# A change to a kernel

A Trainium2 kernel in raw Bass. Each change is traced through the code before it is run; then its result is given, and at the end why.

## The inputs

From the reference program:

~~~python
D_MODEL = 1024
BATCH = 1
SEQ = 128
DEPTH = 2
DEC_BATCH = 1
DEC_SEQ = 256
PAST_LEN = 128
GRID_W = 64
N_EVEN = (DEPTH + 1) // 2
N_ODD = DEPTH // 2
EPS = 1e-6
GLA_HEADS = 4
GLA_DK = 64
GLA_DV = 128
GLA_LOWRANK = 16
GLA_GATE_TEMP = 16.0
GLA_CHUNK = 64
ATT_HEADS = 8
ATT_KV_HEADS = 2
ATT_GROUP = ATT_HEADS // ATT_KV_HEADS
ATT_HD = 64
WINDOW = 128
ATT_BLOCK = 128
ROPE_BASE = 10000.0
ROPE_AXIS_DIMS = ATT_HD // 2
NEG = -1e30
IN_WIDTHS = (GLA_HEADS * GLA_DK, GLA_HEADS * GLA_DK, GLA_HEADS * GLA_DV, GLA_HEADS * GLA_DV,
             ATT_HEADS * ATT_HD, ATT_KV_HEADS * ATT_HD, ATT_KV_HEADS * ATT_HD, 2 * GLA_LOWRANK)
IN_WIDTH = sum(IN_WIDTHS)
IN_SPLITS = tuple(int(v) for v in np.cumsum(IN_WIDTHS)[:-1])
MIX_WIDTH = GLA_HEADS * GLA_DV + ATT_HEADS * ATT_HD
RWKV_HEAD = 64
RWKV_HEADS = D_MODEL // RWKV_HEAD
W_LORA = 64
A_LORA = 64
G_LORA = 128
RWKV_LN_EPS = 64e-5
N_GROUPS = 4
EXP_PER_GROUP = 4
N_EXPERTS = N_GROUPS * EXP_PER_GROUP
TOP_K = 2
~~~

The reference program's inputs, by name, type and shape:

~~~text
x_prompt: float32 [1, 128, 1024]
x_sample: float32 [1, 256, 1024]
c: float32 [1, 1024]
cache_attn_k: float32 [1, 1, 128, 2, 64]
cache_attn_v: float32 [1, 1, 128, 2, 64]
state_gla: float32 [1, 1, 2, 4, 64, 128]
state_rwkv: float32 [1, 1, 2, 16, 64, 64]
c_ctx: float32 [1024]
ada_w: float32 [2, 1024, 6144]
ada_b: float32 [2, 6144]
norm_mix: float32 [2, 1024]
norm_ffn: float32 [2, 1024]
norm_out: float32 [1024]
ev_w_in: float32 [1, 1024, 2336]
ev_w_out: float32 [1, 1024, 1024]
gla_dec_w: float32 [1, 2, 16, 256]
gla_dec_b: float32 [1, 2, 256]
gla_norm: float32 [1, 128]
att_sink: float32 [1, 8]
rw_mu: float32 [1, 6, 1024]
rw_wr: float32 [1, 1024, 1024]
rw_wk: float32 [1, 1024, 1024]
rw_wv: float32 [1, 1024, 1024]
rw_wo: float32 [1, 1024, 1024]
rw_w0: float32 [1, 2, 1024]
rw_w1: float32 [1, 2, 1024, 64]
rw_w2: float32 [1, 2, 64, 1024]
rw_a0: float32 [1, 2, 1024]
rw_a1: float32 [1, 2, 1024, 64]
rw_a2: float32 [1, 2, 64, 1024]
rw_g1: float32 [1, 1024, 128]
rw_g2: float32 [1, 128, 1024]
rw_kk: float32 [1, 1024]
rw_ka: float32 [1, 1024]
rw_rk: float32 [1, 16, 64]
rw_lnx_w: float32 [1, 1024]
rw_lnx_b: float32 [1, 1024]
moe_w_grp: float32 [2, 1024, 4]
moe_b_grp: float32 [2, 4]
moe_w_exp: float32 [2, 1024, 16]
moe_b_exp: float32 [2, 16]
moe_w_gate: float32 [2, 16, 1024, 512]
moe_w_up: float32 [2, 16, 1024, 512]
moe_w_down: float32 [2, 16, 512, 1024]
~~~

## The kernel

This version passes the check below. Parts that the changes do not touch are left out, as marked.

~~~python
from contextlib import ExitStack
import numpy as np
import concourse.bass as bass
from concourse import mybir
F32 = mybir.dt.float32
I32 = mybir.dt.int32
ALU = mybir.AluOpType
ACT = mybir.ActivationFunctionType
AX = mybir.AxisListType.X
P = 128
D = 1024
KC = D // P
# ... lines 13 to 25 left out
NE, NG, EPG, FE = 16, 4, 4, 512
CAP = 96
SLOTS = 2 * T
# ... lines 29 to 34 left out
N_MOE = NE * 6
# ... lines 36 to 58 left out
C_ONES = C_ID + P
# ... lines 60 to 74 left out
def constants():
# ... lines 76 to 82 left out
    def put(at, m):
        c[:64, at:at + CH] = m
        c[64:, at:at + CH] = m
# ... lines 86 to 89 left out
    for n, s in enumerate(LEVELS):
# ... lines 91 to 121 left out
def router_constants():
    c = np.zeros((P, SLOTS + P), np.float32)
    c[:, :SLOTS] = np.arange(SLOTS)
    c[:, SLOTS:] = np.arange(P)[:, None] < np.arange(P)[None, :]
    return c
class Order:
    def __init__(self, eng, sem, past=None):
        self.eng, self.sem, self.past, self.n, self.at = eng, sem, past, 0, 0
# ... lines 130 to 132 left out
    def inc(self, ins):
        ins.then_inc(self.sem, 1)
        self.n += 1
    def wait(self):
        self.eng.wait_ge(self.sem, self.at + self.n)
        if self.past is not None:
            self.eng.sem_inc(self.past, 1)
    def enter(self, i, per):
        self.start, self.per = self.n, per
        self.at = i * per
    def leave(self, turns):
        assert self.n - self.start == self.per, self.n - self.start
        self.n = self.start + self.per * turns
        self.at = 0
def build(nc, xT, cst, rcst, vec, sinkr, ckT, cv, zgla, zrwkv, wrt, brt, dec2, wa2, wstream,
# ... lines 148 to 151 left out
    def sem(name):
        return ctx.enter_context(nc.semaphore(name))
    with ctx:
        ring = sb("ring", RING * TILE)
        XT_ = sb("XT", KC * T)
        HT_ = sb("HT", KC * T)
        C = sb("consts", C_N)
# ... lines 159 to 162 left out
        A = sb("arena", 30880)
        ps = ctx.enter_context(nc.psum_tensor("ps", [P, 8 * 512], F32))
        XT = XT_[:, :].rearrange("p (k t) -> p k t", k=KC)
        HT = HT_[:, :].rearrange("p (k t) -> p k t", k=KC)
# ... lines 167 to 169 left out
        ones = C[:, C_ONES:C_ONES + P]
        heads = C[:, C_HEADS:C_HEADS + P]
        def bank(b, cols=T, at=0):
            return ps[:, b * 512 + at:b * 512 + at + cols]
        def area(at, words, **dims):
            v = A[:, at:at + words]
# ... lines 176 to 179 left out
        w_in = [sem(f"weight_tile_in_slot{i}") for i in range(RING)]
        w_used = sem("weight_tiles_used")
        out_sem = sem("outputs_written")
        n_out = [0]
        issued = [0]
        def stream(sp, end):
            n = issued[0]
            while n < end:
                if n >= RING and n + RING <= end:
                    turns = (end - n) // RING
                    with sp.Fori(0, turns) as i:
                        for j in range(RING):
                            m = n + j
                            sp.wait_ge(w_used, i * RING + (m - RING + 1))
                            sp.dma_start(ring[:, m % RING * TILE:(m % RING + 1) * TILE],
                                         wstream[bass.ds(i * RING + m, 1)].rearrange("a p n -> (a p) n")
# ... lines 196 to 198 left out
                if n >= RING:
                    sp.wait_ge(w_used, n - RING + 1)
                sp.dma_start(ring[:, n % RING * TILE:(n % RING + 1) * TILE], wstream[n]).then_inc(w_in[n % RING], 16)
                n += 1
            issued[0] = n
        def tile_in(pe, n, i=0):
            pe.wait_ge(w_in[n % RING], i * 16 + 16 * (n // RING + 1))
        def tile(n, **dims):
            names = " ".join(dims)
            return ring[:, n % RING * TILE:(n % RING + 1) * TILE].rearrange(f"p ({names}) -> p {names}", **dims)
        def linear(pe, at, chunks, rhs, ready, freed, rhs_wait=None, last_of=2, first=0):
            if rhs_wait is not None:
                pe.wait_ge(*rhs_wait)
            for m in chunks:
                n = at + m // 2
                if m % 2 == 0:
                    tile_in(pe, n)
                if m - first >= 8:
                    pe.wait_ge(freed, m - 7)
                w = tile(n, k=KC, c=256)
                for k in range(KC):
                    mm = pe.matmul(bank(m % 8), w[:, k, m % 2 * P:m % 2 * P + P], rhs[:, k, :],
                                   start=k == 0, stop=k == KC - 1)
                mm.then_inc(ready, 1)
                if m % 2 == 1:
                    pe.wait_ge(ready, m + 1)
                    pe.sem_inc(w_used, 1)
        s_small, s_state = sem("small_inputs_in"), sem("x_in")
        s_cond, s_ada, s_ada_ev = sem("cond_silu_ready"), sem("ada_products_ready"), sem("ada_chunks_stored")
        s_dve, s_act, s_pool = sem("dve_order"), sem("act_order"), sem("pool_order")
        dve_o, act_o = Order(nc.vector, s_dve), Order(nc.scalar, s_act)
        SC = area(0, 2 * KC, k=KC, c=2)
        ROWS = area(2 * KC, N_ADA * 256)
        with nc.Block() as block:
            @block.sync
            def _(sp):
                stream(sp, AT_IN + RING)
            @block.scalar
            def _(act):
                act.dma_start(V[:, :], vec).then_inc(s_small, 16)
                act.dma_start(C[:, :], cst).then_inc(s_small, 16)
                act.dma_start(SINK[:, :], sinkr.partition_broadcast(P)).then_inc(s_small, 16)
                act.dma_start(XT_[:, :], xT).then_inc(s_state, 16)
                act.wait_ge(s_small, 48)
                act.activation(SC, V[:, V_COND:V_COND + 2 * KC].rearrange("p (k c) -> p k c", c=2),
                               ACT.Silu).then_inc(s_cond, 1)
                act.wait_ge(s_state, 16)
                with act.Fori(0, N_ADA // RING) as i:
                    for b in range(RING // 2):
                        act.wait_ge(w_used, i * RING + (2 * b + 2))
                        act.activation(ROWS[0:2, bass.ds(i * (RING * 256) + b * 512, 512)], bank(b, 512)[0:2],
                                       ACT.Copy).then_inc(s_ada_ev, 1)
            @block.tensor
            def _(pe):
                pe.wait_ge(s_cond, 1)
                with pe.Fori(0, N_ADA // RING) as i:
                    for j in range(RING):
                        if j % 2 == 0:
                            pe.wait_ge(s_ada_ev, i * (RING // 2) + (j // 2 + 1))
                        tile_in(pe, j, i)
                        w = tile(j, k=KC, c=256)
                        for k in range(KC):
                            mm = pe.matmul(bank(j // 2, 256, j % 2 * 256)[0:2], SC[:, k, :], w[:, k, :],
                                           start=k == 0, stop=k == KC - 1)
                        mm.then_inc(w_used, 1)
                pe.wait_ge(s_ada_ev, N_ADA // 2 + RING // 2)
                for m in range(2 * MC):
                    mm = pe.transpose(bank(4, 2, 2 * m), ROWS[0:2, P * m:P * m + P], ident[0:2, 0:2])
                mm.then_inc(s_ada, 1)
            @block.vector
            def _(dve):
                dve.wait_ge(s_small, 48)
                dve.sem_inc(s_ada_ev, RING // 2)
                dve.wait_ge(s_ada, 1)
                b = V[:, V_ADA_B:V_ADA_B + 2 * MC].unsqueeze(2).broadcast_to([P, 2 * MC, 2])
                dve_o(dve.tensor_tensor(MOD[:, :].rearrange("p (m c) -> p m c", c=2),
                                        bank(4, 4 * MC).rearrange("p (m c) -> p m c", c=2), b, ALU.add))
                for l in range(2):
                    for w, vn in ((0, V_NMIX), (1, V_NFFN)):
                        nw = V[:, vn + l * KC:vn + (l + 1) * KC].unsqueeze(2).broadcast_to([P, KC, 2])
# ... lines 279 to 284 stand in the diff
        def norm_block(l, w, end, save=None):
            n = norms[0]
            norms[0] += 1
            RS, VAR = area(0, T), area(T, T)
            with nc.Block() as block:
                @block.sync
                def _(sp):
# ... lines 292 to 298 stand in the diff
                        act.wait_ge(s_xn, n * KC + k + 1)
                        if l is None:
                            act_o(act.activation(HT[:, k, :], HT[:, k, :], ACT.Copy,
                                                 scale=V[:, V_NOUT + k:V_NOUT + k + 1]))
                            continue
                        for c, a, b in STREAMS:
                            act_o.inc(act.activation(HT[:, k, a:b], HT[:, k, a:b], ACT.Identity,
                                                     bias=mod[:, l, 3 * w, k, c:c + 1],
                                                     scale=gain[:, l, w, k, c:c + 1]))
                    act_o.wait()
                    if l is None:
                        act.dma_start(yT, HT_[:, :]).then_inc(out_sem, 16)
                        n_out[0] += 16
# ... lines 312 to 323 stand in the diff
                    dve_o(dve.reciprocal(RS, VAR))
                    for k in range(KC):
                        dve.tensor_tensor(HT[:, k, :], XT[:, k, :], RS, ALU.mult).then_inc(s_xn, 1)
        norm_block(0, 0, AT_IN + RING)
        a_ = [0]
        def take(words):
            a_[0] += words
            return a_[0] - words
        QG = area(take(2 * T), 2 * T, c=2, t=T)
        KG = area(take(2 * T), 2 * T, c=2, t=T)
        GVT = area(take(4 * T), 4 * T, h=4, t=T)
        SG = area(take(4 * T), 4 * T, h=4, t=T)
        at_aq = take(8 * T)
        AQK = area(at_aq, 8 * T, h=8, t=T)
        AK = area(take(2 * T), 2 * T, h=2, t=T)
        AVT = area(take(T), T)
        LRT = area(take(T), T)
        VR = area(take(T), T, a=3, d=P)
        GVR = area(take(2 * NCH * GV), 2 * NCH * GV, r=2, n=NCH, v=GV)
        LD = area(take(4 * T), 4 * T, r=2, d=2, t=T)
        CK = area(take(2 * P), 2 * P, h=2, t=P)
        CV = area(take(P), P, h=2, e=HD)
        DEC = area(take(4 * P), 4 * P)
        at_tmp = a_[0]
        OT = HT
        s_in, s_in_ev, s_side = sem("projection_ready"), sem("projection_stored"), sem("side_inputs_in")
        with nc.Block() as block:
            @block.sync
            def _(sp):
                sp.dma_start(CK[0:HD], ckT).then_inc(s_side, 16)
                sp.dma_start(CV, cv).then_inc(s_side, 16)
                sp.dma_start(DEC[0:2 * LR, :], dec2).then_inc(s_side, 16)
                stream(sp, AT_OUT + N_OUT)
                sp.wait_ge(s_side, 48)
            @block.tensor
            def _(pe):
                linear(pe, AT_IN, range(18), HT, s_in, s_in_ev)
                tile_in(pe, AT_IN + 9)
                pe.wait_ge(s_in_ev, 11)
                w = tile(AT_IN + 9, k=KC, c=256)
                for k in range(KC):
                    mm = pe.matmul(bank(2)[0:2 * LR, :], w[:, k, 0:2 * LR], HT[:, k, :], start=k == 0, stop=k == KC - 1)
                mm.then_inc(s_in, 1)
                pe.wait_ge(s_in, 19)
                pe.sem_inc(w_used, 1)
            @block.scalar
            def _(act):
                for m in range(19):
                    act.wait_ge(s_in, m + 1)
                    o = bank(m % 8)
                    if m < 2:
                        last = act.activation(QG[:, m, :], o, ACT.Copy, scale=HD ** -0.5)
                    elif m < 4:
                        last = act.activation(KG[:, m - 2, :], o, ACT.Copy)
                    elif m < 8:
                        last = act.activation(GVT[:, m - 4, :], o, ACT.Copy)
                    elif m < 12:
                        last = act.activation(SG[:, m - 8, :], o, ACT.Silu)
                    elif m < 16:
                        h = 2 * (m - 12)
                        act.activation(AQK[0:HD, h, :], o[0:HD], ACT.Copy, scale=HD ** -0.5)
                        last = act.activation(AQK[0:HD, h + 1, :], o[HD:P], ACT.Copy, scale=HD ** -0.5)
                    elif m == 16:
                        act.activation(AK[0:HD, 0, :], o[0:HD], ACT.Copy)
                        last = act.activation(AK[0:HD, 1, :], o[HD:P], ACT.Copy)
                    elif m == 17:
                        last = act.activation(AVT, o, ACT.Copy)
                    else:
                        last = act.activation(LRT[0:2 * LR, :], o[0:2 * LR], ACT.Copy)
                    last.then_inc(s_in_ev, 1)
        ROT = area(at_tmp, 10 * LAT, h=10, t=LAT)
        Z_ = area(at_tmp + 10 * LAT, 4 * T, r=2, d=2, t=T)
        E_ = area(at_tmp + 10 * LAT + 4 * T, 4 * T, r=2, d=2, t=T)
        assert at_tmp + 10 * LAT + 8 * T <= 30880
        s_rows, s_ldp, s_rope, s_free = sem("value_rows_ready"), sem("decay_products_ready"), sem("rotated_ready"), sem("rope_banks_read")
        s_z, s_l = sem("decay_argument_ready"), sem("decay_log_ready")
        with nc.Block() as block:
            @block.scalar
            def _(act):
# ... lines 403 to 479 left out
        s_sc, s_scr, s_nm, s_p, s_pn = (sem("scores_ready"), sem("scores_read"), sem("row_max_ready"), sem("probs_ready"),
                                        sem("probs_normalised"))
        s_pt, s_ptc, s_ao, s_aoc = sem("probs_turned"), sem("turned_probs_stored"), sem("attention_ready"), sem("attention_stored")
        with nc.Block() as block:
# ... lines 484 to 486 left out
            def _(pe):
# ... lines 488 to 506 left out
                def mix(u):
# ... lines 508 to 515 left out
                    for a, v in enumerate(vs):
# ... lines 517 to 600 left out
        def lanes_at(s):
            return [(a, d, n[s]) for a, (d, n) in enumerate(LANES) if s < len(n)]
        s_tot, s_b, s_e, s_qk, s_am, s_ams, s_zin = (
            sem("gla_totals_ready"), sem("gla_cumulated_ready"), sem("gla_exps_ready"), sem("gla_operands_ready"),
            sem("gla_matrices_ready"), sem("gla_matrices_stored"), sem("gla_state_in"))
        s_go, s_gz, s_goc, s_gzc = (sem("gla_chunk_ready"), sem("gla_state_products_ready"), sem("gla_chunk_stored"),
                                    sem("gla_state_updated"))
# ... lines 608 to 728 left out
        s_go2, s_gsq, s_gss, s_gv, s_gsd = (sem("gla_sum_ready"), sem("gla_squares_ready"), sem("gla_square_sums_ready"),
                                            sem("gla_variance_ready"), sem("gla_std_ready"))
        O4 = area(at_aq, 4 * T)
        SQ4 = area(at_aq + 4 * T, 4 * T)
        with nc.Block() as block:
# ... lines 734 to 749 left out
            def _(act):
                act.wait_ge(s_go2, 1)
                act.activation(SQ4, O4, ACT.Square).then_inc(s_gsq, 1)
# ... lines 753 to 755 left out
            def _(pe):
                pe.wait_ge(s_gsq, 1)
                for h in range(4):
                    mm = pe.matmul(bank(h), ones, SQ4[:, T * h:T * h + T], start=True, stop=True)
                mm.then_inc(s_gss, 1)
        def out_block(l, at, src, end, name):
            s_o, s_oc = sem(name + "_ready"), sem(name + "_added")
            with nc.Block() as block:
# ... lines 764 to 767 left out
                def _(pe):
                    linear(pe, at, range(8), src, s_o, s_oc)
                @block.vector
                def _(dve):
                    for m in range(KC):
                        dve.wait_ge(s_o, m + 1)
                        for c, a, b in STREAMS:
                            last = dve.scalar_tensor_tensor(out=XT[:, m, a:b], in0=bank(m)[:, a:b],
                                                            scalar=mod[:, l, 2, m, c:c + 1], in1=XT[:, m, a:b],
# ... lines 777 to 779 left out
        def moe_block(l, at, end):
# ... lines 781 to 788 left out
            MK = area(r0 + 432, 3 * NE, a=3, e=NE)
            SLOT = area(r0 + 480, 3 * NE, a=3, e=NE)
            CNT = area(r0 + 531, 1)
            CNTI = A[:, r0 + 532:r0 + 533].bitcast(I32)
            OFF = area(r0 + 533, NE)
            OFFI = A[:, r0 + 549:r0 + 549 + NE].bitcast(I32)
            ONE = area(r0 + 565, 3 * NE, a=3, e=NE)
            S12 = area(r0 + 613, 6, x=2, a=3)
            RC = area(r0 + 619, SLOTS + P)
            b0 = r0 + 619 + SLOTS + P
            IOTA, BEFORE = RC[:, 0:SLOTS], RC[:, SLOTS:SLOTS + P]
            s_rw, s_lg, s_m, s_ex, s_mk, s_rk, s_gu, s_silu, s_hid, s_dn, s_acc, s_ord = (sem(tag + n) for n in (
# ... lines 801 to 804 left out
            with nc.Block() as block:
# ... lines 806 to 812 left out
                def _(pe):
                    pe.wait_ge(s_rw, 48)
                    for a in range(3):
                        for k in range(KC):
                            mm = pe.matmul(bank(0, 20, 20 * a), HT[:, k, P * a:P * a + P], WR[:, k, :],
# ... lines 818 to 820 left out
                    for a in range(3):
                        for b in range(a + 1):
                            pe.matmul(bank(1, NE, NE * a), ones if b < a else BEFORE, MK[:, b], start=b == 0, stop=b == a)
                    for b in range(3):
                        mm = pe.matmul(bank(1, NE, NE * 3), ones, MK[:, b], start=b == 0, stop=b == 2)
# ... lines 826 to 836 left out
                def _(dve):
# ... lines 838 to 864 left out
                    dve_o(dve.tensor_scalar(RW[:, :, 40:41], RW[:, :, 50:51], -1.0, None, ALU.mult))
                    dve.sem_inc(s_m, 1)
                    dve_o(dve.tensor_tensor(sel2, F1, F2, ALU.add))
                    mk4 = MK.rearrange("p a (g j) -> p a g j", g=NG)
                    dve_o(dve.tensor_tensor(mk4, gb, sel2.unsqueeze(2).broadcast_to([P, 3, NG, EPG]), ALU.mult))
                    dve.sem_inc(s_mk, 1)
                    chosen = (RW[:, :, 56:60], RW[:, :, 60:64])
                    for f, kept in zip((F1, F2), chosen):
                        dve_o.inc(dve.tensor_copy(kept, f))
                    dve.wait_ge(s_ex, 1)
                    x1, den = RW[:, :, 49:50], RW[:, :, 53:54]
                    dve_o(dve.tensor_scalar(den, x1, 1.0, None, ALU.add))
                    dve_o(dve.tensor_tensor(den, den, RW[:, :, 48:49], ALU.mult))
                    dve_o(dve.reciprocal(RW[:, :, 54:55], den))
                    dve_o(dve.tensor_tensor(RW[:, :, 55:56], RW[:, :, 54:55], x1, ALU.mult))
                    dve_o(dve.tensor_tensor(F1, F1, RW[:, :, 54:55].broadcast_to([P, 3, 4]), ALU.mult))
                    dve_o(dve.tensor_tensor(F2, F2, RW[:, :, 55:56].broadcast_to([P, 3, 4]), ALU.mult))
                    dve_o(dve.tensor_tensor(F1, F1, F2, ALU.add))
                    dve_o(dve.tensor_tensor(by_group, gb, F1.unsqueeze(2).broadcast_to([P, 3, NG, EPG]), ALU.mult))
                    dve.wait_ge(s_rk, 1)
                    totals = bank(1, NE, NE * 3)
                    dve_o(dve.tensor_reduce(CNT, totals, AX, ALU.max))
                    dve_o(dve.tensor_copy(CNTI, CNT))
                    dve_o(dve.tensor_tensor_scan(OFF, C[:, C_ONES:C_ONES + NE], totals, 0.0, ALU.mult, ALU.add))
                    dve_o(dve.tensor_tensor(OFF, OFF, totals, ALU.subtract))
                    dve_o.inc(dve.tensor_copy(OFFI, OFF))
                    dve_o(dve.tensor_tensor(SLOT, bank(1, 3 * NE).rearrange("p (a e) -> p a e", a=3),
                                            OFF.unsqueeze(1).broadcast_to([P, 3, NE]), ALU.add))
                    for x, kept in enumerate(chosen):
                        one4 = ONE.rearrange("p a (g j) -> p a g j", g=NG)
                        dve_o(dve.tensor_tensor(one4, gb, kept.unsqueeze(2).broadcast_to([P, 3, NG, EPG]), ALU.mult))
                        dve_o(dve.tensor_tensor(ONE, ONE, SLOT, ALU.mult))
                        dve_o(dve.tensor_reduce(S12[:, x, :].unsqueeze(2), ONE, AX, ALU.add))
            TOK = area(b0, KC * (SLOTS + CAP), k=KC, s=SLOTS + CAP)
            o1 = b0 + KC * (SLOTS + CAP)
            OUTT = area(o1, KC * (SLOTS + CAP), k=KC, s=SLOTS + CAP)
            o2 = o1 + KC * (SLOTS + CAP)
            HR = area(o2, 3 * D, a=3, d=D)
            SEL = area(o2 + 3 * D, 3 * SLOTS, a=3, s=SLOTS)
            SELG = area(o2 + 3 * D + 3 * SLOTS, 3 * SLOTS, a=3, s=SLOTS)
            NST = SLOTS // P
            OUTR = area(o2, NST * D, s=NST, d=D)
            o3 = o2 + 3 * D + 6 * SLOTS
            SGT = area(o3, NST * T, s=NST, t=T)
            HIDG = area(o3 + NST * T, 4 * CAP, f=4, s=CAP)
            SLG = area(o3 + NST * T + 4 * CAP, 2 * CAP, b=2, s=CAP)
            assert o3 + NST * T + 6 * CAP <= 30880 and NST * D <= 3 * D + 6 * SLOTS
            GB = area(b0, NE * T, e=NE, t=T)
            HID = area(b0 + NE * T, 4 * T, f=4, t=T)
            SL = area(b0 + (NE + 4) * T, 2 * T, b=2, t=T)
            GT = area(b0 + (NE + 6) * T, T)
            s_hr, s_sl, s_ga, s_hg, s_tr, s_sgt, s_tr2, s_ou, s_ous = (sem(tag + n) for n in (
                "token_rows_stored", "slots_ready", "gather_ready", "gather_stored", "turned_ready",
                "turned_gates_stored", "turned_outputs_stored", "expert_out_ready", "expert_out_stored"))
            with nc.Block() as block:
                @block.sync
                def _(sp):
                    stream(sp, end)
                def gathered_pe(pe):
                    for j in range(6):
                        for i in range(4):
                            k = 4 * (j % 2) + i
                            mm = pe.transpose(bank(j, P, P * i), HT[:, k, P * (j // 2):P * (j // 2) + P], ident)
                        if j % 2:
                            mm.then_inc(s_ga, 1)
                    pe.wait_ge(s_hr, 3)
                    pe.wait_ge(s_sl, 1)
                    for g in range(2 * KC):
                        if g >= 8:
                            pe.wait_ge(s_hg, g - 7)
                        for a in range(3):
                            mm = pe.matmul(bank(g % 8), HR[:, a, P * (g // 2):P * (g // 2) + P],
                                           SEL[:, a, T * (g % 2):T * (g % 2) + T], start=a == 0, stop=a == 2)
                        mm.then_inc(s_ga, 1)
                    pe.wait_ge(s_sl, 2)
                    for s in range(NST):
                        pe.wait_ge(s_hg, 9 + s)
                        for a in range(3):
                            mm = pe.transpose(bank(s, P, P * a), SELG[:, a, P * s:P * s + P], ident)
# ... lines 944 to 978 stand in the diff
                            pe.wait_ge(s_tr2, g - 7)
                        for i in range(4):
                            k = 4 * (g % 2) + i
                            mm = pe.transpose(bank(g % 8, P, P * i), OUTT[:, k, P * (g // 2):P * (g // 2) + P], ident)
                        mm.then_inc(s_tr, 1)
                    pe.wait_ge(s_tr2, 2 * NST)
                    for m in range(KC):
                        for s in range(NST):
                            mm = pe.matmul(bank(m), OUTR[:, s, P * m:P * m + P], SGT[:, s, :], start=s == 0, stop=s == NST - 1)
                        mm.then_inc(s_dn, 1)
                def gathered_act(act):
                    for a in range(3):
                        act.wait_ge(s_ga, a + 1)
                        act.activation(HR[:, a, :], ps[:, 1024 * a:1024 * a + 1024], ACT.Copy).then_inc(s_hr, 1)
                    for g in range(2 * KC):
                        act.wait_ge(s_ga, 4 + g)
                        act.activation(TOK[:, g // 2, T * (g % 2):T * (g % 2) + T], bank(g % 8), ACT.Copy).then_inc(s_hg, 1)
                    for s in range(NST):
                        act.wait_ge(s_tr, s + 1)
                        act.activation(SGT[:, s, :], bank(s), ACT.Copy).then_inc(s_sgt, 1)
                    with act.Fori(0, NE) as e:
                        for f in range(4):
# ... lines 1001 to 1006 stand in the diff
                                       ACT.Copy).then_inc(s_tr2, 1)
                def gathered_dve(dve):
                    order = Order(dve, s_ord)
                    def choose(out, gates):
                        for x in range(2):
                            for a in range(3):
                                if x == 0:
                                    last = dve.tensor_scalar(out[:, a, :], IOTA, S12[:, 0, a:a + 1],
                                                             RW[:, a, 54:55] if gates else 1.0, ALU.is_equal, ALU.mult)
                                else:
                                    tmp = GTMP[:, a, :]
                                    order(dve.tensor_scalar(tmp, IOTA, S12[:, 1, a:a + 1],
                                                            RW[:, a, 55:56] if gates else 1.0, ALU.is_equal, ALU.mult))
                                    last = dve.tensor_tensor(out[:, a, :], out[:, a, :], tmp, ALU.add)
                                order.inc(last)
                        order.wait()
                        dve.sem_inc(s_sl, 1)
                    GTMP = OUTT[:, 0:3, 0:SLOTS]
                    choose(SEL, False)
                    order.inc(dve.memset(TOK[:, :, SLOTS:SLOTS + CAP], 0.0))
                    choose(SELG, True)
                    dve.sem_inc(s_hid, 2)
                    dve.sem_inc(s_ous, 2)
                    with dve.Fori(0, NE) as e:
                        first = dve.value_load(OFFI[0:1, bass.ds(e, 1)], min_val=0, max_val=SLOTS)
                        for f in range(4):
                            dve.wait_ge(s_silu, e * 4 + (f + 1))
                            dve.tensor_tensor(HIDG[:, f, :], SLG[:, f % 2, :], bank(f % 2, CAP, CAP),
# ... lines 1035 to 1040 stand in the diff
                    for m in range(KC):
                        dve.wait_ge(s_dn, m + 1)
                        for c, a, b in STREAMS:
                            order.inc(dve.scalar_tensor_tensor(out=XT[:, m, a:b], in0=bank(m)[:, a:b],
                                                               scalar=mod[:, l, 5, m, c:c + 1], in1=XT[:, m, a:b],
                                                               op0=ALU.mult, op1=ALU.add))
                    order.wait()
                def general_pe(pe):
                    for a in range(3):
                        mm = pe.transpose(bank(1, P, P * a)[0:NE], GATES[:, a, :], ident)
                    mm.then_inc(s_tr, 1)
                    pe.wait_ge(s_sgt, 1)
                    for e in range(NE):
                        if e >= 4:
                            pe.wait_ge(s_hg, e - 3)
                        pe.matmul(bank(4 + e % 4), ident[0:NE, e:e + 1].broadcast_to([NE, P]), GT[0:NE, :],
                                  start=True, stop=True).then_inc(s_ga, 1)
                    pe.wait_ge(s_hg, NE)
                    with pe.Fori(0, NE) as e:
                        for f in range(4):
                            pe.wait_ge(s_hid, e * 4 + (f + 1))
                            for w in range(2):
                                n = at + 2 * (f // 2) + w
                                if f % 2 == 0:
                                    tile_in(pe, n, e)
                                wt = tile(n, k=KC, c=256)
                                for k in range(KC):
                                    mm = pe.matmul(bank(2 * (f % 2) + w), wt[:, k, f % 2 * P:f % 2 * P + P], HT[:, k, :],
                                                   start=k == 0, stop=k == KC - 1)
                            mm.then_inc(s_gu, 1)
                            if f % 2 == 1:
                                pe.wait_ge(s_gu, e * 4 + (f + 1))
                                pe.sem_inc(w_used, 2)
                        pe.wait_ge(s_hid, e * 4 + 6)
                        for m in range(8):
                            n = at + 4 + m // 4
                            if m % 4 == 0:
                                tile_in(pe, n, e)
                            pe.wait_ge(s_acc, e * 8 + (m + 1))
                            wt = tile(n, f=4, c=512)
                            for f in range(4):
                                mm = pe.matmul(bank(4 + m % 4), wt[:, f, m % 4 * P:m % 4 * P + P], HID[:, f, :],
                                               start=f == 0, stop=f == 3)
                            mm.then_inc(s_dn, 1)
                            if m % 4 == 3:
                                pe.wait_ge(s_dn, e * 8 + (m + 1))
                                pe.sem_inc(w_used, 1)
                def general_act(act):
                    act.wait_ge(s_tr, 1)
                    act.activation(GT[0:NE, :], bank(1)[0:NE], ACT.Copy).then_inc(s_sgt, 1)
                    for e in range(NE):
                        act.wait_ge(s_ga, e + 1)
                        act.activation(GB[:, e, :], bank(4 + e % 4), ACT.Copy).then_inc(s_hg, 1)
                    with act.Fori(0, NE) as e:
                        for f in range(4):
                            act.wait_ge(s_gu, e * 4 + (f + 1))
                            act.wait_ge(s_hid, e * 4 + (f + 1))
                            act.activation(SL[:, f % 2, :], bank(2 * (f % 2)), ACT.Silu).then_inc(s_silu, 1)
                def general_dve(dve):
                    order = Order(dve, s_ord)
                    dve.sem_inc(s_hid, 2)
                    dve.sem_inc(s_acc, 4)
                    dve.wait_ge(s_hg, NE)
                    with dve.Fori(0, NE) as e:
                        order.enter(e, 4)
                        for f in range(4):
                            dve.wait_ge(s_silu, e * 4 + (f + 1))
                            order(dve.tensor_tensor(SL[:, f % 2, :], SL[:, f % 2, :], bank(2 * (f % 2) + 1), ALU.mult))
                            dve.tensor_tensor(HID[:, f, :], SL[:, f % 2, :],
                                              GB[:, bass.ds(e, 1), :].rearrange("p a t -> p (a t)"),
                                              ALU.mult).then_inc(s_hid, 1)
                        order.leave(NE)
                        for m in range(8):
                            dve.wait_ge(s_dn, e * 8 + (m + 1))
                            dve.wait_ge(s_acc, e * 8 + (m + 1))
                            dve.tensor_tensor(ACC[:, m, :], ACC[:, m, :], bank(4 + m % 4), ALU.add).then_inc(s_acc, 1)
                    dve.wait_ge(s_acc, 4 + 8 * NE)
                    for m in range(KC):
                        for c, a, b in STREAMS:
                            order.inc(dve.scalar_tensor_tensor(out=XT[:, m, a:b], in0=ACC[:, m, a:b],
                                                               scalar=mod[:, l, 5, m, c:c + 1], in1=XT[:, m, a:b],
                                                               op0=ALU.mult, op1=ALU.add))
                    order.wait()
                def by_load(eng, gathered, general):
                    most = eng.value_load(CNTI[0:1, 0:1])
                    with eng.If(most < CAP + 1):
# ... lines 1127 to 1151 left out
        s_xx, s_xm, s_pj, s_pjc, s_wa = (sem("shift_ready"), sem("mixed_input_ready"), sem("rwkv_product_ready"),
                                         sem("rwkv_product_stored"), sem("second_factors_in"))
        with nc.Block() as block:
# ... lines 1155 to 1161 left out
            def _(dve):
                for _, a, b in STREAMS:
                    dve_o.inc(dve.tensor_tensor(XX[:, :, a + 1:b - 1], HT[:, :, a:b - 2], HT[:, :, a + 2:b], ALU.add))
                    dve_o.inc(dve.tensor_copy(XX[:, :, a:a + 1], HT[:, :, a + 1:a + 2]))
                    dve_o.inc(dve.tensor_copy(XX[:, :, b - 1:b], HT[:, :, b - 2:b - 1]))
                dve_o.wait()
                dve_o(dve.scalar_tensor_tensor(out=XX.rearrange("p k t -> p (k t)"), in0=XX.rearrange("p k t -> p (k t)"),
                                               scalar=0.5, in1=HT_[:, :], op0=ALU.mult, op1=ALU.subtract))
                done = (0, 0, 8, 16, 24, 26)
                for x, mu in enumerate(MIX):
                    if x >= 2:
                        dve.wait_ge(s_pj, done[x])
                    for k in range(KC):
                        last = dve.scalar_tensor_tensor(out=XM[x % 2][:, k, :], in0=XX[:, k, :],
                                                        scalar=V[:, V_MU + KC * mu + k:V_MU + KC * mu + k + 1],
                                                        in1=HT[:, k, :], op0=ALU.mult, op1=ALU.add)
# ... lines 1178 to 1181 left out
            def _(pe):
# ... lines 1183 to 1185 left out
                tile_in(pe, AT_LORA)
# ... lines 1187 to 1197 left out
                pe.sem_inc(w_used, 1)
                tile_in(pe, AT_GATE)
# ... lines 1200 to 1210 left out
                pe.sem_inc(w_used, 1)
# ... lines 1212 to 1265 left out
        (s_ic, s_si, s_lo, s_sg, s_ldr, s_cum, s_ksq, s_kss, s_kr, s_krr, s_cu, s_ex2, s_op, s_ma, s_ms, s_bon, s_rt, s_rst, s_cc, s_inv,
         s_ll, s_ls, s_lr, s_rh, s_rhs, s_so, s_sos, s_st, s_out, s_os, s_zu, s_osum, s_mean, s_osq, s_var2, s_vs, s_or, s_pd,
         s_po) = (
            sem("rw_" + name) for name in (
# ... lines 1270 to 1277 left out
        s_past = sem("rw_products_past_a_wait")
        pool_o = Order(nc.gpsimd, s_pool, sem("rw_pool_past_a_wait"))
# ... lines 1280 to 1285 left out
        def msk(at):
            return C[:, at:at + 2 * CH].rearrange("p (d i) -> p d i", d=2).unsqueeze(2).broadcast_to([P, 2, NCH, CH])
        def msk1(at, d):
            return C[:, at + d * CH:at + d * CH + CH].unsqueeze(1).broadcast_to([P, NCH, CH])
        def each_pair(eng, core, prep):
            prep(eng, 0)
            with eng.Fori(0, KC - 1) as c:
# ... lines 1293 to 1295 left out
        with nc.Block() as block:
            @block.sync
            def _(sp):
                sp.sem_inc(s_po, 16)
                with sp.Fori(0, KC) as c:
                    sp.wait_ge(s_pd, c + 1)
                    for g, h in enumerate(halves):
                        sp.dma_start(ZV[h, g, 0:2], zrwkv[bass.ds(c, 1)].rearrange("r p d v -> (r p) d v")[h]
                                     ).then_inc(s_si, 16)
                    sp.wait_ge(s_zu, c * 3 + 2)
                    sp.dma_start(rwkv_out[bass.ds(c, 1)].rearrange("r p d v -> (r p) d v"), ZF).then_inc(s_po, 16)
                sp.wait_ge(s_po, 16 * KC + 16)
            def prep_act(act, j):
                for x, src in enumerate((RT, KT, VT)):
                    act.activation(RKV[:, x, :], src[:, bass.ds(j, 1), :].rearrange("p a t -> p (a t)"), ACT.Copy)
                act.activation(W2C, WA2[:, :, bass.ds(j, 1), :].rearrange("p d a c -> p d (a c)"), ACT.Copy)
                act.activation(PV, V[:, bass.ds(j * PAIR_VECS + V_PAIR, PAIR_VECS)], ACT.Copy).then_inc(s_ic, 1)
# ... lines 1313 to 1396 left out
            def core_act(act, c, prep):
                act.wait_ge(s_pd, c + 1)
                for x, b in enumerate((0, 3, 5)):
                    act.wait_ge(s_rt, c * 3 + (x + 1))
                    for g, h in enumerate(halves):
# ... lines 1402 to 1410 left out
                for g, h in enumerate(halves):
# ... lines 1412 to 1420 left out
            def core_dve(dve, c, prep):
                v_ = RKV[:, 2, :]
                for g, h in enumerate(halves):
# ... lines 1424 to 1441 left out
                for n, (v, bk, cm) in enumerate(((AB, 2, C_STRICT), (None, 6, None), (M1F, 4, C_INCL), (RM, 6, C_INCL))):
# ... lines 1443 to 1479 left out
                for s in range(4):
# ... lines 1481 to 1486 left out
                    if s < 3:
                        more = len(lanes_at(s + 1))
                        for g, h in enumerate(halves):
# ... lines 1490 to 1502 left out
                    for g, h in enumerate(halves):
# ... lines 1504 to 1532 left out
                dve.tensor_tensor(OT[:, bass.ds(c, 1), :].rearrange("p a t -> p (a t)"), OD[:, 0],
                                  GG[:, bass.ds(c, 1), :].rearrange("p a t -> p (a t)"), ALU.mult).then_inc(s_pd, 1)
            def core_pe(pe, c, prep):
# ... lines 1536 to 1538 left out
                def each(bk, left, right, some=chunks, swap=0, wide=CH):
                    for d, n in some:
                        for g, h in enumerate(halves):
# ... lines 1542 to 1548 left out
                def turned(v, order, bk):
                    for x, n in enumerate(order):
# ... lines 1551 to 1594 left out
                for s in range(4):
                    ln = [(g, h, FIRST[s] + a, a, d, n) for g, h in enumerate(halves) for a, d, n in lanes_at(s)]
# ... lines 1597 to 1627 left out
            def _(pool):
                prep_pool(pool, 0)
                with pool.Fori(0, KC - 1) as c:
# ... lines 1631 to 1634 left out
            def _(dve):
# ... lines 1636 to 1640 left out
                with dve.Fori(0, KC - 1) as c:
# ... lines 1642 to 1660 left out
def lay_out(i):
# ... lines 1662 to 1702 left out
    for l, at in ((0, AT_MOE0), (1, AT_MOE1)):
        for e in range(NE):
            t = at + 6 * e
# ... lines 1706 to 1708 left out
    for n, name in enumerate(("rw_wr", "rw_wk", "rw_wv")):
# ... lines 1710 to 1733 left out
~~~

## The check

Each version is built for the chip and then run in the instruction-level simulator with its race detector on. The run must end, and the outputs must be finite and agree with the reference within bounds. A version can fail by a data race, a semaphore race, a deadlock, NaN or inf, wrong values, a read of memory that it has not written, or a refusal by the build. The simulator fills memory that was never written with NaN and refuses most reads of bytes that still belong to an earlier tile. The race detector takes semaphore waits and drains, with what follows from them, as order. Queue order serves between TensorE's matmuls and transposes, except in the row-tile case below; on another engine it does not order a compute instruction's write after an earlier compute instruction's read, whatever the distance. It also counts as data races, when nothing orders them, two engines on one PSUM bank and 32-partition quadrant, reads included; two matmuls from different row tiles of one tiling mode into one bank and quadrant; and two Pool instructions in which different Q7 cores both read or both write the same 16 partitions, the cores being counted from each operand's start partition. A wait on an engine's compute instruction covers its earlier compute instructions. Most reads of SBUF or PSUM bytes last written under another tensor's name are refused, padding included.

## Change 1, to the kernel above

~~~diff
--- before.py
+++ after.py
@@ -279,6 +279,7 @@
                         last = dve.scalar_tensor_tensor(out=gain[:, l, w], in0=mod[:, l, 3 * w + 1], scalar=1.0,
                                                         in1=nw, op0=ALU.add, op1=ALU.mult)
                         dve_o(last)
+        s_sqs = sem("squares_of_chunks_added")
         s_sq, s_ss, s_var, s_sd, s_rs, s_xn = (sem("squares_ready"), sem("square_sums_ready"), sem("variance_ready"),
                                                sem("std_ready"), sem("rstd_ready"), sem("normalised_ready"))
         norms = [0]
@@ -292,7 +293,8 @@
                     stream(sp, end)
                 @block.scalar
                 def _(act):
-                    act.activation(HT_[:, :], XT_[:, :], ACT.Square).then_inc(s_sq, 1)
+                    for k in range(KC):
+                        act.activation(HT[:, k, :], XT[:, k, :], ACT.Square).then_inc(s_sq, 1)
                     act.wait_ge(s_var, n + 1)
                     act.activation(VAR, VAR, ACT.Sqrt).then_inc(s_sd, 1)
                     for k in range(KC):
@@ -312,12 +314,14 @@
                         act.wait_ge(out_sem, n_out[0])
                 @block.tensor
                 def _(pe):
-                    pe.wait_ge(s_sq, n + 1)
-                    for k in range(KC):
-                        mm = pe.matmul(bank(0), ones, HT[:, k, :], start=k == 0, stop=k == KC - 1)
-                    mm.then_inc(s_ss, 1)
+                    pe.wait_ge(s_sqs, n + 1)
+                    pe.matmul(bank(0), ones, RS, start=True, stop=True).then_inc(s_ss, 1)
                 @block.vector
                 def _(dve):
+                    for k in range(1, KC):
+                        dve.wait_ge(s_sq, n * KC + k + 1)
+                        dve_o(dve.tensor_tensor(RS, HT[:, 0, :] if k == 1 else RS, HT[:, k, :], ALU.add))
+                    dve.sem_inc(s_sqs, 1)
                     dve.wait_ge(s_ss, n + 1)
                     dve.tensor_scalar(VAR, bank(0), 1.0 / D, EPS, ALU.mult, ALU.add).then_inc(s_var, 1)
                     dve.wait_ge(s_sd, n + 1)
@@ -944,35 +948,33 @@
                         mm.then_inc(s_tr, 1)
                     pe.wait_ge(s_hg, 2 * KC)
                     pe.wait_ge(s_sgt, NST)
-                    with pe.Fori(0, NE) as e:
-                        first = pe.value_load(OFFI[0:1, bass.ds(e, 1)], min_val=0, max_val=SLOTS)
-                        for f in range(4):
-                            pe.wait_ge(s_hid, e * 4 + (f + 1))
-                            for w in range(2):
-                                n = at + 2 * (f // 2) + w
-                                if f % 2 == 0:
-                                    tile_in(pe, n, e)
-                                wt = tile(n, k=KC, c=256)
-                                for k in range(KC):
-                                    mm = pe.matmul(bank(f % 2, CAP, CAP * w), wt[:, k, f % 2 * P:f % 2 * P + P],
-                                                   TOK[:, k, bass.ds(first, CAP)], start=k == 0, stop=k == KC - 1)
-                            mm.then_inc(s_gu, 1)
-                            if f % 2 == 1:
-                                pe.wait_ge(s_gu, e * 4 + (f + 1))
-                                pe.sem_inc(w_used, 2)
-                        pe.wait_ge(s_hid, e * 4 + 6)
-                        for j in range(2):
-                            n = at + 4 + j
-                            tile_in(pe, n, e)
-                            wt = tile(n, f=4, c=512)
-                            pe.wait_ge(s_ous, e * 2 + (j + 1))
-                            for m in range(4):
-                                for f in range(4):
-                                    mm = pe.matmul(bank(4 + j, CAP, CAP * m), wt[:, f, P * m:P * m + P], HIDG[:, f, :],
-                                                   start=f == 0, stop=f == 3)
-                            mm.then_inc(s_ou, 1)
-                            pe.wait_ge(s_ou, e * 2 + (j + 1))
-                            pe.sem_inc(w_used, 1)
+                    with pe.Fori(0, NE // 2) as i:
+                        firsts = [pe.value_load(OFFI[0:1, bass.ds(i * 2 + u, 1)], min_val=0, max_val=SLOTS)
+                                  for u in range(2)]
+                        for u, first in enumerate(firsts):
+                            e = i * 2 + u
+                            for f in range(4):
+                                pe.wait_ge(s_hid, e * 4 + (f + 1))
+                                for w in range(2):
+                                    n = at + 2 * (f // 2) + w
+                                    if f % 2 == 0:
+                                        tile_in(pe, n, e)
+                                    wt = tile(n, k=KC, c=256)
+                                    for k in range(KC):
+                                        mm = pe.matmul(bank(f % 2, CAP, CAP * w), wt[:, k, f % 2 * P:f % 2 * P + P],
+                                                       TOK[:, k, bass.ds(first, CAP)], start=k == 0, stop=k == KC - 1)
+                                mm.then_inc(s_gu, 1)
+                            pe.wait_ge(s_hid, e * 4 + 6)
+                            for j in range(2):
+                                n = at + 4 + j
+                                tile_in(pe, n, e)
+                                wt = tile(n, f=4, c=512)
+                                pe.wait_ge(s_ous, e * 2 + (j + 1))
+                                for m in range(4):
+                                    for f in range(4):
+                                        mm = pe.matmul(bank(4 + j, CAP, CAP * m), wt[:, f, P * m:P * m + P], HIDG[:, f, :],
+                                                       start=f == 0, stop=f == 3)
+                                mm.then_inc(s_ou, 1)
                     pe.wait_ge(s_ous, 2 * NE + 2)
                     for g in range(2 * NST):
                         if g >= 8:
@@ -1001,6 +1003,8 @@
                             act.wait_ge(s_gu, e * 4 + (f + 1))
                             act.wait_ge(s_hid, e * 4 + (f + 1))
                             act.activation(SLG[:, f % 2, :], bank(f % 2, CAP), ACT.Silu).then_inc(s_silu, 1)
+                            if f % 2 == 1:
+                                act.sem_inc(w_used, 2)
                     for g in range(2 * NST):
                         act.wait_ge(s_tr, NST + g + 1)
                         act.activation(OUTR[:, g // 2, 512 * (g % 2):512 * (g % 2) + 512], bank(g % 8, 512),
@@ -1035,6 +1039,7 @@
                                               ALU.mult).then_inc(s_hid, 1)
                         for j in range(2):
                             dve.wait_ge(s_ou, e * 2 + (j + 1))
+                            dve.sem_inc(w_used, 1)
                             dve.wait_ge(s_ous, e * 2 + (j + 1))
                             dve.tensor_copy(OUTT[:, 4 * j:4 * j + 4, bass.ds(first, CAP)],
                                             bank(4 + j, 4 * CAP).rearrange("p (m s) -> p m s", m=4)).then_inc(s_ous, 1)
~~~

### Trace

1. The diff, hunk by hunk.
   - A new semaphore `s_sqs` is made once, before `norm_block`.
   - In the norm's ScalarE part, one Square over `HT_` becomes eight per-chunk Squares, each raising `s_sq`.
   - In the norm's TensorE and VectorE parts, eight accumulating matmuls into bank 0 become one matmul on `RS`. VectorE sums the chunks into `RS` first.
   - In `gathered_pe`, the expert loop is unrolled by two, with two `value_load`s per trip. The self-waits on `s_gu` and `s_ou` go, and so does every `pe.sem_inc(w_used, ...)`.
   - In `gathered_act`, `act.sem_inc(w_used, 2)` is added after f = 1 and f = 3.
   - In `gathered_dve`, `dve.sem_inc(w_used, 1)` is added after each wait on `s_ou`.

2. Norm counts. ScalarE raises `s_sq` by 8 per norm. VectorE waits for `n * KC + k + 1`: for n = 0 that is 2 at k = 1, 5 at k = 4 and 8 at k = 7. For n = 1 it is 10 to 16. The value 2 means chunks 0 and 1 have both landed, since one engine raises it in order. `s_sqs` gains 1 per norm and PE waits for n + 1. The counts agree.

3. Is `RS` written before its reads? At k = 1 the sum takes `HT[:, 0, :]` and writes `RS`; from k = 2 it reads `RS`. Each sum goes through `dve_o(...)`, whose `__call__` is in left-out lines 130 to 132. The passing code uses it for dependent steps such as `den`, so it raises and waits. `dve.sem_inc(s_sqs, 1)` therefore follows a completed last sum, and the matmul reads whole data. Closed, subject to those unseen lines.

4. Overwrites in the norm. `dve.reciprocal(RS, VAR)` writes `RS` after VectorE waits for `s_ss`, which the matmul raises on completion. The later write to `HT[:, k, :]` follows VectorE's own reads of it, which `dve_o` waited for, and ScalarE's Square, covered by `s_sq`. ScalarE's scaling of `HT` still waits on `s_xn`. Bank 0 is read after `s_ss`. The operands are fp32 SBUF with 384 or fewer columns, the result is fp32 in one bank, and a single matmul with `start=True, stop=True` sets the accumulation correctly. The sum over partitions of the chunk sum equals the old sum. The norm closes.

5. The unrolled expert loop. `e = i * 2 + u` runs 0, 1 at i = 0; 6, 7 at i = 3; 14, 15 at i = 7. Waits such as `e * 4 + (f + 1)` reach 64 at the end, and `e * 4 + 6` reaches 66, equal to the 2 preset plus 64 products. `s_ous` waits reach 2 * 15 + 2 = 32, below the 34 total. `tile_in(pe, n, e)` adds e * 16 per slot, as the general path does with six tiles per expert. The offsets are read from `OFFI` at 2i and 2i + 1 before the first use, after PE waited on `s_sl` as before. No count moves.

6. Did the removed PE self-waits guard anything else? PSUM bank f % 2 is rewritten only after `s_hid` has passed `e * 4 + (f + 1)`, meaning the product of two fs before is done. That product follows its SiLU by `s_silu`. Banks 4 and 5 are guarded by `s_ous`. `HIDG` for the next expert is rewritten by VectorE after it has waited on both `s_ou` values of the previous one. The self-waits served only to place the `w_used` increments at matmul completion.

7. Are tiles released only after use? ScalarE releases two after `act.wait_ge(s_gu, e * 4 + (f + 1))` at f = 1 and f = 3, so both the w = 0 and w = 1 tiles are read by then. VectorE releases one after `dve.wait_ge(s_ou, e * 2 + (j + 1))`, so tile `at + 4 + j` is read. Each increment taken alone is late enough, and six per expert is the old total, so no deadlock from the sum.

8. The increments now come from two engines onto one semaphore that the sync engine waits on at every value: `sp.wait_ge(w_used, n - RING + 1)`. Is their mutual order fixed? Let B be the count before expert e. The intended sequence is ScalarE to B + 2, ScalarE to B + 4, VectorE to B + 5, VectorE to B + 6.

9. First pair: ScalarE's second release against VectorE's first. VectorE waits for `s_ou` at 2e + 1. PE raises that after `pe.wait_ge(s_hid, e * 4 + 6)`, which needs the f = 3 product, which needs `s_silu` at 4e + 4. That is raised by the f = 3 activation itself. `act.sem_inc(w_used, 2)` stands after that activation, and nothing signals from it. So the chain orders VectorE's release after the activation, not after ScalarE's increment. VectorE may take B + 2 to B + 3 before ScalarE adds 2. The sync engine's wait for B + 3 may then be met by either engine's increment, and so may its wait for B + 5.

10. Second pair: VectorE's j = 1 release of expert e against ScalarE's f = 1 release of e + 1. ScalarE needs `s_gu` at 4e + 6 and `s_hid` at 4(e + 1) + 2 = 4e + 6. The latter is already met by expert e's four products plus the preset 2. PE can issue the f = 0 and f = 1 matmuls of e + 1 with `s_hid` waits of 4e + 5 and 4e + 6, both met without VectorE passing its j = 1 wait. Before that wait VectorE also has `dve.wait_ge(s_ous, e * 2 + (j + 1))` and the j = 0 copy to issue. So ScalarE can carry B + 5 to B + 7 while VectorE's last one is outstanding, and the wait for B + 6 can be met by a different increment than intended.

11. Is the data hurt? In step 10, `s_gu` at 4e + 6 comes after the j = 1 matmuls on PE, which complete in program order, so tile `at + 5` is read anyway. In step 9, the f = 3 matmuls are likewise done. No stale tile or wrong value follows; but a wait on `w_used` such as the one for B + 3 can be met by the increment of either engine, with no order between the two, which is a semaphore race. The sync engine does stream during this block: `stream(sp, end)`, and with at least 96 tiles per layer against a small ring it waits on `w_used` at these values.

12. Could other code supply the order? `s_ada_ev` also has two incrementing engines, but there PE's first wait can be met only by VectorE's preset, and ScalarE's first increment follows from it. No such link joins the two releases here. `value_load` and the loop bounds add no cross-engine wait between ScalarE and VectorE after the release.

13. Weighing. The norm change and the unrolling hold on the printed lines, with `Order.__call__` unseen. The fault is the split of `w_used` between ScalarE and VectorE. It arises from the order relation, so a detector should see it on any schedule, from the first gathered expert on. The forecast is a semaphore race on `w_used`, with values otherwise right.

Verdict before the run: it fails with a semaphore race (chance of passing: 8 in 100).

### Result

The version failed with a semaphore race.

~~~text
SemaphoreRace: DVE (I-3713) increments semaphore 106:weight_tiles_used from 66 to 67 and is not ordered after SP (I-8573)'s wait for it >= 65, which can be met by Activation (I-3541) (incremented it to 66) and also by this update: on hardware the wait may pass after either.
~~~

## Trying a fix

Step 9 found this fault. Its second ScalarE release is Activation I-3541, reaching 66; its first VectorE release is DVE I-3713, 66 to 67. SP I-8573's wait for 65 lies between them. All gathered releases need one ordered chain; VectorE already waits on `s_silu` and `s_ou`.

~~~diff
--- before.py
+++ after.py
@@ -1004,6 +1004,4 @@
                             act.wait_ge(s_hid, e * 4 + (f + 1))
                             act.activation(SLG[:, f % 2, :], bank(f % 2, CAP), ACT.Silu).then_inc(s_silu, 1)
-                            if f % 2 == 1:
-                                act.sem_inc(w_used, 2)
                     for g in range(2 * NST):
                         act.wait_ge(s_tr, NST + g + 1)
@@ -1036,4 +1034,6 @@
                         for f in range(4):
                             dve.wait_ge(s_silu, e * 4 + (f + 1))
+                            if f % 2 == 1:
+                                dve.sem_inc(w_used, 2)
                             dve.tensor_tensor(HIDG[:, f, :], SLG[:, f % 2, :], bank(f % 2, CAP, CAP),
                                               ALU.mult).then_inc(s_hid, 1)
~~~

VectorE now makes every gathered release in program order. Its `s_silu` wait follows ScalarE's `s_gu` wait, so both tiles have been read; six releases per expert remain. PE's closing `s_ous` wait puts its later `w_used` increments after VectorE's last. No wait is added, and likely no new cycle arises. The remaining risk is a fault later in the run that the first race hid, in the unrolled loop or a later norm. Chance of passing: 88 in 100.

The patched version passed the check.

The pass confirms that VectorE's program order settles the releases in the simulator; the patched version was not run on a chip. The patch cures the fault: the unrolled loop stays free of PE's self-waits and no wait is added. It gives up ScalarE's share of the releases, so the first four tiles of an expert are released only once their f = 1 or f = 3 SiLU has completed. No other printed place needs mending. The try says that the wait for 65 lies between the two releases, but nothing placed it there: ScalarE's release from 64 to 66 could meet it, and so could VectorE's release, which was not ordered after it. One chain for all the releases is enough, but it is not the only order that would do.

## Why change 1 failed

A release that could meet a wait in place of one that the wait counted must be ordered after that wait, or after the releases it counted; this follows from how at-least waits are judged. Before the change PE alone released tiles in this block, in program order. For the data only the checker objects: each release follows a wait on finished matmuls, and the Trainium skill's TensorE page has matmuls complete in program order (not run on a chip).

The trace in hindsight. The forecast was right, and step 9 decided it. Step 3 rested on the left-out call of `Order`; the pass of the patched version, which keeps the norm change and the unrolling, settles that doubt for the simulator, though no run tested either hunk alone. The second pair, in step 10, was not named by the message; the patched version removes it too, because VectorE alone releases in the expert loop. Step 11's finding that no data is hurt stands on the code and was not run on a chip.

To carry over. When a change moves increments of one counting semaphore onto two engines, check that each later increment is ordered after the other engine's increment itself, or after the wait it served, not merely after the instruction just before that increment.
